# A change to a kernel

A Trainium2 kernel in Tile. Each change is traced through the code before it is run; then its result is given, and at the end why.

## The inputs

From the reference program:

~~~python
D_MODEL = 1024
BATCH = 1
SEQ = 512
DEPTH = 1
GRID_W = 64
CTX_LEN = 256
D_CONV = 1024
CONV_WIDTH = 31
N_HEADS = 8
QK_NOPE = 128
QK_ROPE = 64
V_DIM = 128
Q_LORA = 384
KV_LORA = 256
ROPE_THETA = 10000.0
Q_BLOCK = 128
ATTN_SCALE = (QK_NOPE + QK_ROPE) ** -0.5
D_FF = ((8 * D_MODEL // 3 + 255) // 256) * 256
EPS = 1e-6
_OFF_Q = 2 * D_CONV
_OFF_KV = _OFF_Q + Q_LORA
_OFF_KR = _OFF_KV + KV_LORA
_OFF_GATE = _OFF_KR + QK_ROPE
D_IN = _OFF_GATE + 2 * D_MODEL
kernel_name = "hybrid_conformer_mla_dit_block"
_first_inputs = setup_inputs
_narrow_inputs = setup_inputs
~~~

The reference program's inputs, by name, type and shape:

~~~text
x: float32 [1, 512, 1024]
c: float32 [1, 1024]
ctx: float32 [1, 256, 1024]
c_ctx: float32 [1024]
w_mod: float32 [1, 1024, 6144]
b_mod: float32 [1, 6144]
g_mix: float32 [1, 1024]
g_ffn: float32 [1, 1024]
w_in: float32 [1, 1024, 4800]
g_q: float32 [1, 384]
g_kv: float32 [1, 256]
w_uq: float32 [1, 384, 1536]
w_ukv: float32 [1, 256, 2048]
w_o_mla: float32 [1, 1024, 1024]
w_dw: float32 [1, 31, 1024]
b_dw: float32 [1, 1024]
ln_g: float32 [1, 1024]
ln_b: float32 [1, 1024]
w_pw: float32 [1, 1024, 1024]
w_out: float32 [1, 1024, 1024]
w_13: float32 [1, 1024, 5632]
w_2: float32 [1, 2816, 1024]
g_final: float32 [1024]
~~~

## The kernel

This version passes the check below.

~~~python
import itertools
from contextlib import ExitStack, contextmanager
import numpy as np
import concourse.bass as bass
import concourse.tile as tile
from concourse import mybir
from concourse._compat import with_exitstack
F32 = mybir.dt.float32
F32R = mybir.dt.float32r
AF = mybir.ActivationFunctionType
ALU = mybir.AluOpType
AX = mybir.AxisListType
ET = mybir.EngineType
PSUM = bass.MemoryType.PSUM
P = 128
D = 1024
KD = D // P
S = 512
C = 256
H = 8
TAPS = 31
PAD = TAPS // 2
FF = 2816
KF = FF // P
EPS = 1e-6
TAPS_LATER = 3000
WB = 512
GA = 4
CA = (0, 2, 3, 3, 3, 3, 3, 3)
CB = (6, 5, 5, 5, 5, 5, 5, 8)
G1 = (1, 3, 3, 3, 3, 3, 3, 3)
POOL_LO = (1, 2, 3)
G2 = (6, 5)
NB0 = 2
NB1 = 7
W_BUFS = 6
CQ = 4
CONV1 = 18
LO_P = (1, 1, 0)
WK_AT = (1, 4)
MODS = (3, 3, 3)
MCOLS = (2, 4, 7)
POOL_TAPS = (31, 0, 31, 0, 31, 0, 31, 0)
PE_KC = (2, 2, 2, 2, 2, 2, 2, 2)
WARM = (34, 9, 3)
SCALE = (128 + 64) ** -0.5
VEC = {}
_off = 0
for _n, _w in (("c", 8), ("cc", 8), ("b_mod", 48), ("g_mix", 8), ("g_ffn", 8), ("g_q", 3), ("g_kv", 2),
               ("b_dw", 8), ("ln_g", 8), ("ln_b", 8), ("g_final", 8), ("w_dw", 8 * TAPS)):
    VEC[_n] = (_off, _off + _w)
    _off += _w
NVEC = _off
@with_exitstack
def block_kernel(ctx: ExitStack, tc: tile.TileContext, I, out):
    nc = tc.nc
    pe, act, dve, pool, sp = nc.tensor, nc.scalar, nc.vector, nc.gpsimd, nc.sync
    cp = ctx.enter_context(tc.tile_pool(name="cp", bufs=1))
    wp = ctx.enter_context(tc.tile_pool(name="wp", bufs=3))
    ap = ctx.enter_context(tc.tile_pool(name="ap", bufs=60))
    tp = ctx.enter_context(tc.tile_pool(name="tp", bufs=3))
    sm = ctx.enter_context(tc.tile_pool(name="sm", bufs=4))
    bp = ctx.enter_context(tc.tile_pool(name="bp", bufs=4))
    pp = ctx.enter_context(tc.tile_pool(name="pp", bufs=1, space=PSUM))
    count = [0]
    def nm(s):
        count[0] += 1
        return f"{s}{count[0]}"
    @contextmanager
    def later(offset):
        tc.cur_priority += offset
        yield
        tc.cur_priority -= offset
    def slot(dt=F32, n=512):
        return ap.tile([P, n], dt, tag="act", name=nm("a"))
    def temp(n=512, dt=F32):
        return tp.tile([P, n], dt, tag="tmp", name=nm("t"))
    def small(n, tag="sm"):
        return sm.tile([P, n], F32, tag=f"{tag}{n}", name=nm("s"))
    def pair():
        return (bp.tile([P, 512], F32R, tag="ph", name=nm("ph"), bufs=3),
                bp.tile([P, 512], F32R, tag="pl", name=nm("pl"), bufs=3))
    def split_scaled(src, hi, lo):
        act.activation(hi, src, AF.Copy, scale=SCALE)
        dve.scalar_tensor_tensor(out=lo, in0=src, scalar=SCALE, in1=hi.bitcast(F32), op0=ALU.mult, op1=ALU.subtract)
    def split(src, hi, lo):
        act.copy(hi, src)
        dve.tensor_tensor(out=lo, in0=src, in1=hi.bitcast(F32), op=ALU.subtract)
    def load_w(src, n=1024):
        raw = wp.tile([P, n], F32, tag="wr", name=nm("wr"))
        sp.dma_start(out=raw, in_=src)
        return raw
    def w_slots(n):
        return tuple([wp.tile([P, WB], F32R, tag=t, name=nm(t), bufs=W_BUFS)[:, 0:min(WB, n - a)] for a in range(0, n, WB)]
                     for t in ("wh", "wl"))
    def wc(tiles, o, n=P):
        return tiles[o // WB][:, o % WB:o % WB + n]
    def w_hi(w, raw):
        for i, h in enumerate(w[0]):
            act.copy(h, raw[:, i * WB:i * WB + h.shape[-1]])
    def w_lo(w, raw, eng=None):
        for i, (h, l) in enumerate(zip(*w)):
            (eng or dve).tensor_tensor(out=l, in0=raw[:, i * WB:i * WB + h.shape[-1]], in1=h.bitcast(F32), op=ALU.subtract)
    def split_w(raw, n=1024, eng=None):
        w = w_slots(n)
        w_hi(w, raw)
        w_lo(w, raw, eng)
        return w
    def wtile(src, n=1024):
        return split_w(load_w(src, n), n)
    def mm3(ps, wh, wl, ah, al, first, last):
        pe.matmul(ps, lhsT=wh, rhs=ah, start=first, stop=False)
        pe.matmul(ps, lhsT=wh, rhs=al, start=False, stop=False)
        pe.matmul(ps, lhsT=wl, rhs=ah, start=False, stop=last)
    def gemm(ps, w, acts, sl=slice(None)):
        wh, wl = w
        n = len(acts)
        for k, (ah, al) in enumerate(acts):
            mm3(ps, wc(wh, k * P), wc(wl, k * P), ah[:, sl], al[:, sl], k == 0, k == n - 1)
    vec = cp.tile([P, NVEC], F32, name="vec")
    sp.dma_start(out=vec, in_=I["vec"])
    cst = cp.tile([P, 1152], F32, name="cst")
    ident, cos_t, sin_t = cst[:, 0:128], cst[:, 128:640], cst[:, 640:1152]
    stackr = cp.tile([P, 512], F32R, name="stackr")
    def v(name, i=None, n=1):
        a, b = VEC[name]
        return vec[:, a:b] if i is None else vec[:, a + i:a + i + n]
    ones = cp.tile([P, P], F32, name="ones")
    dve.memset(ones, 1.0)
    mhalf = cp.tile([P, 4], F32, name="mhalf")
    dve.memset(mhalf, -0.5)
    sc = cp.tile([P, 16], F32, name="sc")
    act.activation(sc, vec[:, 0:16], AF.Silu)
    bm1 = cp.tile([P, 16], F32, name="bm1")
    dve.tensor_scalar(out=bm1[:, 0:8], in0=v("b_mod", 8, 8), scalar1=1.0, scalar2=None, op0=ALU.add)
    dve.tensor_scalar(out=bm1[:, 8:16], in0=v("b_mod", 32, 8), scalar1=1.0, scalar2=None, op0=ALU.add)
    wdw = cp.tile([P, KD * TAPS], F32, name="wdw")
    dve.tensor_scalar(out=wdw, in0=v("w_dw"), scalar1=0.5, scalar2=None, op0=ALU.mult)
    modc = cp.tile([P, 32], F32, name="modc")
    def rstd_cols(ps, n, nb):
        var = small(nb, "var")
        dve.tensor_scalar(out=var, in0=ps, scalar1=1.0 / n, scalar2=EPS, op0=ALU.mult, op1=ALU.add)
        r = small(nb, "rst")
        pool.tensor_tensor(out=r, in0=var, in1=mhalf[:, 0:nb], op=ALU.pow)
        return r
    def spread(r, nb, psp):
        dg = temp(nb * P)
        dve.tensor_tensor(
            out=dg.rearrange("p (b j) -> p b j", b=nb),
            in0=ident.unsqueeze(1).to_broadcast([P, nb, P]),
            in1=r.unsqueeze(2).to_broadcast([P, nb, P]), op=ALU.mult)
        bc = psp(nb * P)
        pe.matmul(bc, lhsT=ones, rhs=dg, start=True, stop=True)
        return bc
    def colsum(ps, sq, nb, first, last):
        for b in range(nb):
            pe.matmul(ps[:, b:b + 1], lhsT=sq[:, b * P:(b + 1) * P], rhs=ones[:, 0:1],
                      start=first and b == 0, stop=last and b == nb - 1)
    def ps_x(n=512):
        return pp.tile([P, 512], F32, tag="x", name=nm("px"), bufs=4)[:, 0:n]
    def ps_s():
        return pp.tile([P, 1024], F32, tag="s", name=nm("ps"), bufs=2)
    hx = [(slot(F32R), slot(F32R)) for _ in range(KD)]
    def wide():
        return bp.tile([P, 768], F32, tag="p", name=nm("p"))
    def mod_steps(c, after, acc):
        acc += [slot(), slot()]
        for kc in range(8):
            for e in range(2):
                md = wide()[:, 0:512]
                dve.tensor_copy(out=md[:, 0:1], in_=after[:, 0:1])
                sp.dma_start(out=md, in_=I["w_mod25"][c, kc, :, e * 512:e * 512 + 512])
                if kc:
                    dve.scalar_tensor_tensor(out=acc[e], in0=md, scalar=sc[:, kc:kc + 1], in1=acc[e], op0=ALU.mult, op1=ALU.add)
                else:
                    dve.tensor_scalar(out=acc[e], in0=md, scalar1=sc[:, kc:kc + 1], scalar2=None, op0=ALU.mult)
                yield
    def mod_chunk(c, after):
        acc = []
        pump(mod_steps(c, after, acc), 99)
        return acc
    def mod_cols(c, acc):
        ps = ps_x(8)
        for i in range(8):
            pe.matmul(ps[:, i:i + 1], lhsT=acc[i // 4][:, (i % 4) * P:(i % 4 + 1) * P], rhs=ones[:, 0:1], start=True, stop=True)
        col = modc[:, c * 8:c * 8 + 8]
        dve.tensor_tensor(out=col, in0=ps, in1=bm1[:, 8:16] if c == 2 else v("b_mod", 16 + c * 8, 8), op=ALU.add)
        if c == 0:
            dve.tensor_scalar(out=col, in0=col, scalar1=0.5, scalar2=None, op0=ALU.mult)
        elif c == 2:
            dve.tensor_tensor(out=col, in0=col, in1=v("g_ffn", 0, 8), op=ALU.mult)
    xs, mods, wq, hcs, mcs = [], [], [], [], []
    def load_mod(k):
        t = [slot() for _ in range(4)]
        for j in range(4):
            sp.dma_start(out=t[j], in_=I["w_mod01"][k, :, 2 * j:2 * j + 2, :])
        mods.append(t)
        t = wide()
        sp.dma_start(out=t, in_=I["w_q"][k])
        wq.append(t)
    ab = (ps_s(), ps_s())
    accx = [ab[j // 2][:, (j % 2) * 512:(j % 2) * 512 + 512] for j in range(4)] + [ps_x(), ps_x()]
    tiny = ps_x
    def slab(k, kc):
        return mods[k][kc // 2][:, (kc % 2) * 256:(kc % 2) * 256 + 256]
    gm, sss = [], {}
    def gemv(k, a, b):
        if a == 0:
            gm.append(bp.tile([P, 512], F32, tag="ph", name=nm("gm"), bufs=3)[:, 0:256] if PE_KC[k] < 8 else None)
        for kc in range(a, min(b, 8 - PE_KC[k])):
            if kc == 0:
                dve.tensor_scalar(out=gm[k], in0=slab(k, kc), scalar1=sc[:, kc:kc + 1], scalar2=None, op0=ALU.mult)
            else:
                dve.scalar_tensor_tensor(out=gm[k], in0=slab(k, kc), scalar=sc[:, kc:kc + 1],
                                         in1=gm[k], op0=ALU.mult, op1=ALU.add)
    def mod_sum(k, m=None, n=0):
        ps = tiny(2)
        for j in range(2):
            ops = [(slab(k, kc), sc[:, kc:kc + 1]) for kc in range(8 - n, 8)]
            if m is not None:
                ops.append((m, ones[:, 0:1]))
            for i, (l, r) in enumerate(ops):
                pe.matmul(ps[:, j:j + 1], lhsT=l[:, j * P:(j + 1) * P], rhs=r, start=i == 0, stop=i == len(ops) - 1)
        return ps
    def warm(n):
        ps = tiny(P)
        for _ in range(n):
            pe.matmul(ps, lhsT=ones, rhs=ones, start=True, stop=True)
    def shift_scale(k, ps):
        ss = small(2, "ss")
        dve.tensor_scalar(out=ss[:, 0:1], in0=ps[:, 0:1], scalar1=v("b_mod", k), scalar2=None, op0=ALU.add)
        dve.tensor_scalar(out=ss[:, 1:2], in0=ps[:, 1:2], scalar1=bm1[:, k:k + 1], scalar2=v("g_mix", k),
                          op0=ALU.add, op1=ALU.mult)
        return ss
    def pump(it, n):
        for _ in range(n):
            if next(it, it) is it:
                break
    def ctx_steps():
        for k in range(KD):
            for kc in range(KD):
                act.activation(slab(k, kc), slab(k, kc), AF.Copy, scale=sc[:, 8 + kc:9 + kc])
                if kc == KD - 1:
                    ctx_sum(k)
                yield
    def ctx_sum(k):
        md = mods[k]
        for i, j in ((0, 1), (2, 3), (0, 2)):
            pool.tensor_tensor(out=md[i], in0=md[i], in1=md[j], op=ALU.add)
        if k % 2 == 0:
            mcs.append(slot())
        pool.tensor_tensor(out=mcs[-1][:, k % 2 * 256:k % 2 * 256 + 256], in0=md[0][:, 0:256], in1=md[0][:, 256:512], op=ALU.add)
    kva, qa, kvac, cw = [], [], [], []
    conv, o_t = [None] * KD, [None] * H
    def mm_steps(ps, w, acts):
        wh, wl = w
        n = len(acts)
        for k, (ah, al) in enumerate(acts):
            a_, b_ = wc(wh, k * P), wc(wl, k * P)
            for i, (l, r) in enumerate(((a_, ah), (a_, al), (b_, ah))):
                pe.matmul(ps, lhsT=l, rhs=r, start=k == 0 and i == 0, stop=k == n - 1 and i == 2)
                yield
    def conv_steps(i, wg=None, wa=None):
        u = bp.tile([P, S + 2 * PAD], F32, tag="u", name=nm("u"), bufs=4)
        yield u
        ps = ps_x()
        yield from mm_steps(ps, wg or wtile(I["w_in"][3 + KD + i]), hx)
        sg = temp()
        act.activation(sg, ps, AF.Tanh, scale=0.5)
        ps = ps_x()
        yield from mm_steps(ps, wa or wtile(I["w_in"][3 + i]), hx)
        pool.memset(u[:, 0:PAD], 0.0)
        pool.memset(u[:, PAD + S:], 0.0)
        dve.scalar_tensor_tensor(out=u[:, PAD:PAD + S], in0=sg, scalar=1.0, in1=ps, op0=ALU.add, op1=ALU.mult)
    def conv_taps(i, u):
        a = slot()
        conv[i] = a
        for j in range(TAPS):
            wcol = wdw[:, i * TAPS + j:i * TAPS + j + 1]
            on_pool = j >= TAPS - POOL_TAPS[i]
            if j == 0:
                (pool if on_pool else dve).tensor_scalar(
                    out=a, in0=u[:, 0:S], scalar1=wcol, scalar2=v("b_dw", i), op0=ALU.mult, op1=ALU.add)
            elif on_pool:
                t = bp.tile([P, S], F32, tag="tap", name=nm("tap"), bufs=1)
                pool.tensor_tensor(out=t, in0=u[:, j:j + S], in1=wcol.to_broadcast([P, S]), op=ALU.mult)
                pool.tensor_tensor(out=a, in0=a, in1=t, op=ALU.add)
            else:
                dve.scalar_tensor_tensor(out=a, in0=u[:, j:j + S], scalar=wcol, in1=a, op0=ALU.mult, op1=ALU.add)
    def evac(ps, n=512):
        h, l = slot(F32R), slot(F32R)
        split(ps, h, l)
        return h, l
    vt = {}
    def prep_v(wh, wl, g):
        tiles = []
        for j in range(3):
            ps = ps_x()
            for b in range(2):
                tb = 2 * j + b
                for k in range(2):
                    ah, al = kva[k] if tb < 4 else kvac[k]
                    o = (tb if tb < 4 else tb - 4) * P
                    dst = ps[:, b * 256:(b + 1) * 256]
                    rh, rl = wc(wh, k * 256, 256), wc(wl, k * 256, 256)
                    pe.matmul(dst, lhsT=ah[:, o:o + P], rhs=rh, start=k == 0, stop=False)
                    pe.matmul(dst, lhsT=ah[:, o:o + P], rhs=rl, start=False, stop=False)
                    pe.matmul(dst, lhsT=al[:, o:o + P], rhs=rh, start=False, stop=k == 1)
            tiles.append(evac(ps))
        vt[g] = tiles
    kt = {}
    def prep_kx(wh, wl, base):
        ps = ps_x()
        for k in range(2):
            o = base + k * P
            mm3(ps, wc(wh, o), wc(wl, o), kva[k][0], kva[k][1], k == 0, k == 1)
        return evac(ps)
    def prep_kc(wh, wl, base, h, kx):
        ps = ps_x(C)
        for k in range(2):
            o = base + k * P
            mm3(ps, wc(wh, o), wc(wl, o), kvac[k][0], kvac[k][1], k == 0, k == 1)
        kc = slot(F32R)
        split(ps, kc[:, 0:C], kc[:, C:2 * C])
        kt[h] = (kx, (kc[:, 0:C], kc[:, C:2 * C]))
    qn, qs = {}, {}
    def prep_qn(wh, wl, h):
        ps = ps_x()
        for k in range(3):
            mm3(ps, wc(wh, k * P), wc(wl, k * P), qa[k][0], qa[k][1], k == 0, k == 2)
        qn[h] = slot(F32R), slot(F32R)
        split_scaled(ps, *qn[h])
    def prep_qr(wh, wl):
        ps = ps_x()
        for k in range(3):
            o = 384 + k * P
            mm3(ps, wc(wh, o), wc(wl, o), qa[k][0], qa[k][1], k == 0, k == 2)
        return rope_split(rope_ts(ps))
    def rope_ts(ps):
        ts = []
        for tab in (cos_t, sin_t):
            t = temp()
            dve.tensor_tensor(out=t, in0=ps, in1=tab, op=ALU.mult)
            ts.append(t)
        return ts
    def rope_split(ts):
        o = []
        for t in ts:
            o.append(pair())
            split(t, *o[-1])
        return o
    def rope_sum(ps, terms, e):
        for i, hl in enumerate(terms):
            o = (2 * e + i) * P
            for j, x in enumerate(hl):
                pe.matmul(ps, lhsT=stackr[:, o:o + P], rhs=x, start=i + j == 0, stop=i + j == 2)
    def stack_q(h, terms):
        ps = ps_x()
        rope_sum(ps, terms, h % 2)
        t = slot(F32R)
        act.activation(t, ps, AF.Copy, scale=SCALE)
        dve.scalar_tensor_tensor(out=t[64:128, :], in0=ps[64:128, :], scalar=SCALE, in1=t[64:128, :].bitcast(F32),
                                 op0=ALU.mult, op1=ALU.subtract)
        qs[h] = t
    def prep(h):
        o = h % 2 * D
        n = 640 if o else D
        w = wtile(I["w_uq"][h // 2, :, o:o + n], n)
        if o:
            prep_qn(*w, h)
            kx = prep_kx(*w, n - 256)
            prep_kc(*w, n - 256, h, kx)
            return
        terms = prep_qr(*w)
        prep_qn(*w, h)
        kx = prep_kx(*w, n - 256)
        prep_kc(*w, n - 256, h, kx)
        stack_q(h, terms)
        prep_v(*wtile(I["w_uv"][h // 2], 512), h // 2)
        stack_q(h + 1, terms)
    def scores(h, qb):
        qh, ql = qn[h]
        (kxh, kxl), (kch, kcl) = kt[h]
        s = ps_s()
        q0 = qb * P
        for i, (l, rx_, rc_) in enumerate((
                (qh, kxh, kch), (qh, kxl, kcl), (ql, kxh, kch),
                (qs[h], krh, krc[:, 0:C]), (qs[h], krl, krc[:, C:2 * C]))):
            pe.matmul(s[:, 0:512], lhsT=l[:, q0:q0 + P], rhs=rx_, start=i == 0, stop=i == 4)
            pe.matmul(s[:, 512:768], lhsT=l[:, q0:q0 + P], rhs=rc_, start=i == 0, stop=i == 4)
        nmx = small(1, "nmx")
        dve.reduce_max(nmx, s[:, 0:768], axis=AX.X, negate=True)
        p = wide()
        den = small(1, "den")
        act.activation(p, s[:, 0:768], AF.Exp, bias=nmx, accum_out=den)
        r = small(1, "r")
        dve.reciprocal(r, den)
        act.activation(p, p, AF.Copy, scale=r)
        return p
    def attend(h, ps_):
        g, e = h // 2, h % 2
        po = ps_x()
        for kb in range(6):
            pt = ps_x()
            for qb in range(4):
                pe.transpose(pt[:, qb * P:(qb + 1) * P], ps_[qb][:, kb * P:(kb + 1) * P], ident)
            ph, pl = pair()
            split(pt, ph, pl)
            vh, vl = vt[g][kb // 2]
            o = (kb % 2) * 256 + e * P
            mm3(po, vh[:, o:o + P], vl[:, o:o + P], ph, pl, kb == 0, kb == 5)
        a = slot()
        act.copy(a, po)
        o_t[h] = a
    def gate_w(i, after=None):
        raw = wp.tile([P, D], F32, tag="wr", name=nm("wr"))
        if after is not None:
            act.copy(raw[:, 0:1], after[:, 0:1])
        sp.dma_start(out=raw, in_=I["w_in"][i])
        return split_w(raw)
    def gate(i, after=None, w=None):
        w = w or gate_w(i, after)
        ps = ps_x()
        gemm(ps, w, hx)
        t = slot()
        act.activation(t, ps, AF.Tanh, scale=0.5)
        return t
    sg_mla = [None] * KD
    def gate_mla(i, after=None, w=None):
        sg_mla[i] = gate(19 + KD + i, after, w)
    with tc.manual_schedule(engines={ET.PE, ET.DVE, ET.Activation, ET.Pool, ET.SP}):
        for k in range(KD):
            t = slot()
            sp.dma_start(out=t, in_=I["xT"][:, k, :])
            xs.append(t)
        load_mod(0)
        sp.dma_start(out=ident, in_=I["cst"][:, 0:128])
        load_mod(1)
        load_mod(2)
        load_mod(3)
        ssq = slot()
        for k in range(KD):
            sq = ssq if k == 0 else temp()
            act.activation(sq, xs[k], AF.Square)
            if k:
                dve.tensor_tensor(out=ssq, in0=ssq, in1=sq, op=ALU.add)
        warm(WARM[0])
        st = tiny(4)
        colsum(st, ssq, 4, True, True)
        warm(WARM[1])
        w = w_slots(768)
        w_hi(w, wq[0])
        gemv(0, 0, GA)
        r = rstd_cols(st, D, 4)
        w_lo(w, wq[0], pool)
        gemv(0, GA, 8)
        ps = mod_sum(0, gm[0], PE_KC[0])
        bc = spread(r, 4, tiny)
        warm(WARM[2])
        rx = slot()
        ctx_it = ctx_steps()
        for k in range(KD):
            nxt = k + 1 < KD
            if k + 4 < KD:
                load_mod(k + 4)
            if k == 1:
                cs = [slot() for _ in range(4)]
                for j in range(4):
                    sp.dma_start(out=cs[j], in_=I["ctxT"][:, j, :])
                ctxs = [cs[i // 2][:, (i % 2) * C:(i % 2) * C + C] for i in range(KD)]
            if k == 3:
                sp.dma_start(out=cst[:, 128:1152], in_=I["cst"][:, 128:1152])
                mats = slot()
                sp.dma_start(out=mats, in_=I["cst"][:, 1152:1664])
            if k == 4:
                load_c = [load_w(I["w_in"][3 + o]) for o in (KD, 0, KD + 1, 1)]
            pump(ctx_it, CA[k])
            if nxt:
                gemv(k + 1, 0, G1[k])
            ss = shift_scale(k, ps)
            if nxt:
                gemv(k + 1, G1[k], 3)
            hh, hl = hx[k]
            t = temp()
            dve.scalar_tensor_tensor(out=t, in0=xs[k], scalar=ss[:, 1:2], in1=rx if k else bc, op0=ALU.mult, op1=ALU.mult)
            act.activation(hh, t, AF.Identity, bias=ss[:, 0:1])
            if k == 0:
                act.copy(rx, bc)
            if nxt:
                w2 = w_slots(768)
                w_hi(w2, wq[k + 1])
                gemv(k + 1, 3, G2[k > 0])
            dve.scalar_tensor_tensor(out=hl, in0=t, scalar=ss[:, 0:1], in1=hh.bitcast(F32), op0=ALU.add, op1=ALU.subtract)
            if nxt:
                gemv(k + 1, G2[k > 0], 8)
            if nxt:
                w_lo(w2, wq[k + 1], pool if k + 1 in POOL_LO else dve)
            if k >= KD - 2:
                cw.append(split_w(load_c[k - KD + 2]))
            pump(ctx_it, CB[k])
            for j in range(6):
                pe.matmul(accx[j], lhsT=wc(w[0], j * P), rhs=hh, start=k == 0, stop=False)
            if nxt:
                ps = mod_sum(k + 1, gm[k + 1], PE_KC[k + 1])
            for j in range(6):
                pe.matmul(accx[j], lhsT=wc(w[1], j * P), rhs=hh, start=False, stop=False)
            for j in range(6):
                pe.matmul(accx[j], lhsT=wc(w[0], j * P), rhs=hl, start=False, stop=k == KD - 1)
            if nxt:
                w = w2
        def squares(srcs, n):
            o = []
            for p_ in srcs:
                sq = slot(n=n)
                act.activation(sq, p_, AF.Square)
                o.append(sq)
            return o
        def added(o):
            for sq in o[1:]:
                dve.tensor_tensor(out=o[0], in0=o[0], in1=sq, op=ALU.add)
            return o[0]
        def diag(r, n):
            dg = slot(n=n)
            dve.tensor_tensor(
                out=dg.rearrange("p (b j) -> p b j", b=n // P),
                in0=ident.unsqueeze(1).to_broadcast([P, n // P, P]),
                in1=r.unsqueeze(2).to_broadcast([P, n // P, P]), op=ALU.mult)
            return dg
        def bcast(dg, n):
            bc = tiny(n)
            pe.matmul(bc, lhsT=ones, rhs=dg, start=True, stop=True)
            o = slot(n=n)
            act.copy(o, bc)
            return o
        def latent_t(srcs, g, bc, dst, n):
            ts = []
            for i, s_ in enumerate(srcs):
                t = slot(n=n)
                dve.scalar_tensor_tensor(out=t, in0=s_, scalar=v(g, i), in1=bc, op0=ALU.mult, op1=ALU.mult)
                act.copy(dst[i][0], t)
                ts.append(t)
            return ts
        def latent_lo(ts, dst):
            for i, t in enumerate(ts):
                dve.tensor_tensor(out=dst[i][1], in0=t, in1=dst[i][0].bitcast(F32), op=ALU.subtract)
        for n_, lst in ((2, kva), (3, qa)):
            for _ in range(n_):
                lst.append((slot(F32R), slot(F32R)))
        krh, krl = slot(F32R), slot(F32R)
        krc = slot(F32R)
        for _ in range(2):
            h_ = slot(F32R)
            kvac.append((h_[:, 0:C], h_[:, C:2 * C]))
        def ctx_mods(a, b):
            for k in range(a, b):
                m = mcs[k // 2][:, k % 2 * 256:k % 2 * 256 + 256]
                for j in range(2):
                    pe.matmul(pm[:, j * 8 + k:j * 8 + k + 1], lhsT=m[:, j * P:(j + 1) * P], rhs=ones[:, 0:1], start=True, stop=True)
        misc = tiny()
        st_kv, st_q, st_c, st_c2, pm = misc[:, 0:4], misc[:, 4:8], misc[:, 8:10], misc[:, 10:12], misc[:, 16:32]
        steps = conv_steps(0, cw[0], cw[1])
        u0 = next(steps)
        pump(steps, 5)
        kq = squares(accx[2:4], S)
        qq = squares([accx[5], accx[0], accx[1]], S)
        q2 = slot()
        act.copy(q2, accx[5])
        colsum(st_kv, added(kq), 4, True, True)
        r_kv = rstd_cols(st_kv, 256, 4)
        qs_ = added(qq)
        tk = rope_ts(accx[4])
        dg_kv = diag(r_kv, S)
        tk = rope_split(tk)
        act.copy(stackr, mats)
        cw += [w_slots(D)]
        w_hi(cw[2], load_c[2])
        cq = squares(ctxs[:CQ], C)
        pump(steps, 6)
        colsum(st_q, qs_, 4, True, True)
        r_q = rstd_cols(st_q, 384, 4)
        pump(steps, 6)
        bc_kv = bcast(dg_kv, S)
        cq += squares(ctxs[CQ:], C)
        for sq in cq[1:]:
            pool.tensor_tensor(out=cq[0], in0=cq[0], in1=sq, op=ALU.add)
        dg_q = diag(r_q, S)
        rope_sum(accx[4], tk, 0)
        act.copy(krh, accx[4])
        dve.tensor_tensor(out=krl, in0=accx[4], in1=krh.bitcast(F32), op=ALU.subtract)
        pump(steps, 5)
        w_lo(cw[2], load_c[2])
        latent_lo(latent_t(accx[2:4], "g_kv", bc_kv, kva, S), kva)
        bc_q = bcast(dg_q, S)
        for k in range(0, KD, 2):
            ctx_mods(k, k + 2)
            pump(steps, 3)
        load_w8 = [load_w(I["w_in"][1]), load_w(I["w_in"][2]), load_w(I["w_uq"][0, :, 0:D]), load_w(I["w_in"][0]),
                   load_w(I["w_uv"][0], 512)]
        tq = latent_t([accx[0], accx[1], q2], "g_q", bc_q, qa, S)
        pump(steps, 2)
        colsum(st_c, cq[0], 2, True, True)
        r_c = rstd_cols(st_c, D, 2)
        ssc = small(16, "ssc")
        dve.tensor_tensor(out=ssc[:, 0:8], in0=pm[:, 0:8], in1=v("b_mod", 0, 8), op=ALU.add)
        dve.tensor_tensor(out=ssc[:, 8:16], in0=pm[:, 8:16], in1=bm1[:, 0:8], op=ALU.add)
        dve.tensor_tensor(out=ssc[:, 8:16], in0=ssc[:, 8:16], in1=v("g_mix", 0, 8), op=ALU.mult)
        dg_c = diag(r_c, C)
        latent_lo(tq, qa)
        cw += [split_w(load_c[3], D, pool if LO_P[0] else dve)]
        pump(steps, 10)
        rc = bcast(dg_c, C)
        pump(steps, 99)
        steps = conv_steps(1, cw[2], cw[3])
        u1 = next(steps)
        pump(steps, 24)
        ts, wk = [], []
        for k in range(KD + 1):
            if k < KD:
                t = temp(C)
                dve.scalar_tensor_tensor(out=t, in0=ctxs[k], scalar=ssc[:, 8 + k:9 + k], in1=rc, op0=ALU.mult, op1=ALU.mult)
                hc = slot(F32R)
                hcs.append((hc[:, 0:C], hc[:, C:2 * C]))
                act.activation(hcs[k][0], t, AF.Identity, bias=ssc[:, k:k + 1])
                ts.append(t)
            if k:
                dve.scalar_tensor_tensor(out=hcs[k - 1][1], in0=ts[k - 1], scalar=ssc[:, k - 1:k], in1=hcs[k - 1][0].bitcast(F32),
                                         op0=ALU.add, op1=ALU.subtract)
            if k in WK_AT:
                wk.append(split_w(load_w8[len(wk)], D, pool if LO_P[1 + len(wk)] else dve))
        pump(steps, CONV1)
        pkv = ps_x()
        for j in range(2):
            gemm(pkv[:, j * C:(j + 1) * C], wk[j], hcs)
        wu = split_w(load_w8[2])
        kq = squares([pkv[:, 0:C], pkv[:, C:2 * C]], C)
        pump(steps, 5)
        colsum(st_c2, added(kq), 2, True, True)
        r_c2 = rstd_cols(st_c2, 256, 2)
        wkr = split_w(load_w8[3])
        dg_c = diag(r_c2, C)
        pump(steps, 99)
        terms = prep_qr(*wu)
        prep_qn(*wu, 0)
        bc_c = bcast(dg_c, C)
        pkr = ps_x(C)
        gemm(pkr, wkr, hcs)
        latent_lo(latent_t([pkv[:, 0:C], pkv[:, C:2 * C]], "g_kv", bc_c, kvac, C), kvac)
        wv = split_w(load_w8[4], 512)
        split(pkr, krc[:, 0:C], krc[:, C:2 * C])
        stack_q(0, terms)
        kx = prep_kx(*wu, 768)
        stack_q(1, terms)
        prep_kc(*wu, 768, 0, kx)
        prep_v(*wv, 0)
    with later(TAPS_LATER):
        conv_taps(0, u0)
        conv_taps(1, u1)
    for h in range(H):
        pr = [scores(h, qb) for qb in range(2)]
        if h < 6:
            it = conv_steps(h + 2)
            u = next(it)
            pump(it, 24)
        pr += [scores(h, qb) for qb in range(2, 4)]
        if h < 6:
            pump(it, 99)
            with later(TAPS_LATER):
                conv_taps(h + 2, u)
        if h + 1 < H:
            prep(h + 1)
        if h == 6:
            gate_mla(0, o_t[4])
        if h == 7:
            gate_mla(1, o_t[5])
            gate_mla(2, o_t[5])
        attend(h, pr)
    for i in range(3, KD):
        gate_mla(i, o_t[6])
    if True:
        maccs = [[], [], []]
        mods_it = itertools.chain(*(mod_steps(i, o_t[7], maccs[i]) for i in range(3)))
        tot = slot()
        for i in range(1, KD):
            dve.tensor_tensor(out=tot, in0=conv[0] if i == 1 else tot, in1=conv[i], op=ALU.add)
        sg_conv = [gate(19 + i, o_t[6]) for i in range(2)]
        mean = ps_x()
        pe.matmul(mean, lhsT=ones, rhs=tot, start=True, stop=True)
        ssq = slot()
        for i in range(KD):
            dve.scalar_tensor_tensor(out=conv[i], in0=mean, scalar=-1.0 / D, in1=conv[i], op0=ALU.mult, op1=ALU.add)
            sq = temp() if i else ssq
            act.activation(sq, conv[i], AF.Square)
            if i:
                dve.tensor_tensor(out=ssq, in0=ssq, in1=sq, op=ALU.add)
        for i in range(2, 7):
            sg_conv.append(gate(19 + i, o_t[6]))
            pump(mods_it, MODS[0])
        st = ps_x(4)
        colsum(st, ssq, 4, True, True)
        sg_conv.append(gate(19 + 7, o_t[6]))
        oa = []
        for h in range(H):
            a, b = slot(F32R), slot(F32R)
            split(o_t[h], a, b)
            oa.append((a, b))
        bc = spread(rstd_cols(st, D, 4), 4, ps_x)
        yc = []
        for i in range(KD):
            dve.tensor_tensor(out=conv[i], in0=conv[i], in1=bc, op=ALU.mult)
            t = temp()
            act.activation(t, conv[i], AF.Silu, bias=v("ln_b", i), scale=v("ln_g", i))
            a, b = slot(F32R), slot(F32R)
            split(t, a, b)
            yc.append((a, b))
        m1 = []
        for i in range(KD):
            w = wtile(I["w_o"][i])
            ps = ps_x()
            gemm(ps, w, oa)
            dve.scalar_tensor_tensor(out=sg_mla[i], in0=sg_mla[i], scalar=1.0, in1=ps, op0=ALU.add, op1=ALU.mult)
            m1.append(sg_mla[i])
            pump(mods_it, MODS[1])
        mg = []
        for i in range(KD):
            w = wtile(I["w_pw"][i])
            ps = ps_x()
            gemm(ps, w, yc)
            t = sg_conv[i]
            dve.scalar_tensor_tensor(out=t, in0=t, scalar=1.0, in1=ps, op0=ALU.add, op1=ALU.mult)
            dve.tensor_tensor(out=t, in0=t, in1=m1[i], op=ALU.add)
            a, b = slot(F32R), slot(F32R)
            split(t, a, b)
            mg.append((a, b))
            pump(mods_it, MODS[2])
            if i in MCOLS:
                mod_cols(MCOLS.index(i), maccs[MCOLS.index(i)])
        HALF = (slice(0, 256), slice(256, 512))
        x2 = []
        sq2 = slot()
        ssqs = [sq2[:, 0:256], sq2[:, 256:512]]
        def out_tile(i, ps, sl, hf):
            dve.scalar_tensor_tensor(out=x2[i][:, sl], in0=ps, scalar=modc[:, i:i + 1], in1=x2[i][:, sl], op0=ALU.mult, op1=ALU.add)
            for q in hf:
                sq = temp(256)
                act.activation(sq, x2[i][:, HALF[q]], AF.Square)
                if i == 0:
                    dve.tensor_copy(out=ssqs[q], in_=sq)
                else:
                    dve.tensor_tensor(out=ssqs[q], in0=ssqs[q], in1=sq, op=ALU.add)
        for i in range(KD):
            t = slot() if i < 5 else bp.tile([P, S + 2 * PAD], F32, tag="u", name=nm("x2"), bufs=4)[:, 0:S]
            act.copy(t[:, 0:1], m1[0][:, 0:1])
            sp.dma_start(out=t, in_=I["xT"][:, i, :])
            x2.append(t)
        for i in range(5):
            ps = ps_x()
            gemm(ps, wtile(I["w_out"][i]), mg)
            out_tile(i, ps, slice(0, 512), (0, 1))
        wo = {i: wtile(I["w_out"][i]) for i in (5, 6, 7)}
        hx2 = [(slot(F32R), slot(F32R)) for _ in range(KD)]
        gt = []
        def glu(pa, pb):
            a = temp()
            act.activation(a, pa, AF.Silu)
            t = temp()
            dve.tensor_tensor(out=t, in0=pb, in1=a, op=ALU.mult)
            h, l = pair() if len(gt) >= KF - 3 else (slot(F32R), slot(F32R))
            split(t, h, l)
            gt.append((h, l))
        def half(i, q, hooks={}):
            ps = ps_x(256)
            wh, wl = wo[i]
            for k in range(KD):
                if k in hooks:
                    hooks[k]()
                mm3(ps, wc(wh, k * P), wc(wl, k * P), mg[k][0][:, HALF[q]], mg[k][1][:, HALF[q]], k == 0, k == KD - 1)
            return ps
        def half_out(i, q, ps):
            sl = HALF[q]
            dve.scalar_tensor_tensor(out=x2[i][:, sl], in0=ps, scalar=modc[:, i:i + 1], in1=x2[i][:, sl], op0=ALU.mult, op1=ALU.add)
            sq = temp(256)
            act.activation(sq, x2[i][:, sl], AF.Square)
            if i < 7:
                dve.tensor_tensor(out=ssqs[q], in0=ssqs[q], in1=sq, op=ALU.add)
            return sq
        st, bcs, dgs, sq7 = [None, None], [None, None], [None, None], [None, None]
        def n_part(q):
            st[q] = ps_x(2)
            colsum(st[q], ssqs[q], 2, True, False)
        def n_sum(q):
            colsum(st[q], sq7[q], 2, False, True)
        def n_diag(q, r):
            dgs[q] = temp(256)
            dve.tensor_tensor(
                out=dgs[q].rearrange("p (b j) -> p b j", b=2),
                in0=ident.unsqueeze(1).to_broadcast([P, 2, P]),
                in1=r.unsqueeze(2).to_broadcast([P, 2, P]), op=ALU.mult)
        def n_bcast(q):
            bcs[q] = ps_x(256)
            pe.matmul(bcs[q], lhsT=ones, rhs=dgs[q], start=True, stop=True)
        pend = []
        def n_lo():
            if pend:
                q, k, t = pend.pop()
                hh, hl = hx2[k]
                dve.scalar_tensor_tensor(out=hl[:, HALF[q]], in0=t, scalar=modc[:, 8 + k:9 + k], in1=hh[:, HALF[q]].bitcast(F32),
                                         op0=ALU.add, op1=ALU.subtract)
        def n_hx(q, *ks):
            sl = HALF[q]
            for k in ks:
                t = temp(256)
                dve.scalar_tensor_tensor(out=t, in0=x2[k][:, sl], scalar=modc[:, 16 + k:17 + k], in1=bcs[q], op0=ALU.mult, op1=ALU.mult)
                act.activation(hx2[k][0][:, sl], t, AF.Identity, bias=modc[:, 8 + k:9 + k])
                n_lo()
                pend.append((q, k, t))
        def mm_half(ps, w, k, q):
            mm3(ps[:, HALF[q]], wc(w[0], k * P), wc(w[1], k * P), hx2[k][0][:, HALF[q]], hx2[k][1][:, HALF[q]], k == 0, k == KD - 1)
        raw = [load_w(I["w_13"][j]) for j in (0, KF, 1)]
        w13 = [w_slots(D) for _ in range(3)]
        with tc.manual_schedule(engines={ET.PE, ET.DVE, ET.Activation, ET.Pool}):
            half_out(5, 0, half(5, 0))
            half_out(6, 0, half(6, 0))
            ps = half(7, 0, {6: lambda: n_part(0)})
            sq7[0] = half_out(7, 0, ps)
            ps = half(5, 1, {4: lambda: n_sum(0)})
            r = rstd_cols(st[0], D, 2)
            n_diag(0, r)
            half_out(5, 1, ps)
            w_hi(w13[0], raw[0])
            w_lo(w13[0], raw[0], pool)
            ps = half(6, 1, {NB0: lambda: n_bcast(0)})
            n_hx(0, 0, 1)
            half_out(6, 1, ps)
            w_hi(w13[1], raw[1])
            w_lo(w13[1], raw[1], pool)
            n_hx(0, 2, 3)
            ps = half(7, 1, {6: lambda: n_part(1)})
            sq7[1] = half_out(7, 1, ps)
            n_hx(0, 4, 5)
            pa = ps_s()
            pb = ps_s()
            for k in range(KD):
                if k == 4:
                    n_sum(1)
                    r = rstd_cols(st[1], D, 2)
                    w_hi(w13[2], raw[2])
                    w_lo(w13[2], raw[2], pool)
                    n_hx(0, 6, 7)
                    n_diag(1, r)
                    n_lo()
                if k == NB1:
                    n_bcast(1)
                for j in range(2):
                    mm_half(pa[:, j * 512:j * 512 + 512], w13[j], k, 0)
            n_hx(1, *range(KD))
            n_lo()
            for k in range(KD):
                mm_half(pb, w13[2], k, 0)
            for k in range(KD):
                for j in range(2):
                    mm_half(pa[:, j * 512:j * 512 + 512], w13[j], k, 1)
            for k in range(KD):
                mm_half(pb, w13[2], k, 1)
        glu(pa[:, 0:512], pa[:, 512:1024])
        gemm(pb[:, 512:1024], wtile(I["w_13"][KF + 1]), hx2)
        glu(pb[:, 0:512], pb[:, 512:1024])
        for j in range(2, KF):
            ps = ps_s()
            pab = [ps[:, 0:512], ps[:, 512:1024]]
            for e, o in enumerate((j, KF + j)):
                w = wtile(I["w_13"][o])
                gemm(pab[e], w, hx2)
            glu(*pab)
            if j == 4:
                macc = mod_chunk(3, x2[0])
            if j == 14:
                mod_cols(3, macc)
        sq2 = slot()
        ssqs = [sq2[:, 0:256], sq2[:, 256:512]]
        PARTS = ((0, 8), (8, 16), (16, 22))
        def ff_tile(i, ps, sl, hf):
            dve.scalar_tensor_tensor(out=x2[i][:, sl], in0=ps, scalar=modc[:, 24 + i:25 + i], in1=x2[i][:, sl], op0=ALU.mult, op1=ALU.add)
            for q in hf:
                sq = temp(256)
                act.activation(sq, x2[i][:, HALF[q]], AF.Square)
                if i == 0:
                    dve.tensor_copy(out=ssqs[q], in_=sq)
                else:
                    dve.tensor_tensor(out=ssqs[q], in0=ssqs[q], in1=sq, op=ALU.add)
        def w_2(i):
            return [wtile(I["w_2"][i, :, a * P:b * P], (b - a) * P) for a, b in PARTS]
        def w2_gemm(ps, ws, sl, hooks={}):
            for (a, b), (wh, wl) in zip(PARTS, ws):
                for k in range(a, b):
                    if k in hooks:
                        hooks[k]()
                    o = (k - a) * P
                    mm3(ps, wc(wh, o), wc(wl, o), gt[k][0][:, sl], gt[k][1][:, sl], k == 0, k == KF - 1)
        for i in range(KD - 1):
            ps = ps_x()
            w2_gemm(ps, w_2(i), slice(0, 512))
            ff_tile(i, ps, slice(0, 512), (0, 1))
        ws = w_2(KD - 1)
        i = KD - 1
        st, dg, xg = [None, None], [None, None], [slot() for _ in range(KD)]
        def f_part(q):
            st[q] = ps_x(2)
            colsum(st[q], ssqs[q], 2, True, False)
        def f_sum(q, sq):
            colsum(st[q], sq, 2, False, True)
            r = rstd_cols(st[q], D, 2)
            dg[q] = temp(256)
            dve.tensor_tensor(
                out=dg[q].rearrange("p (b j) -> p b j", b=2),
                in0=ident.unsqueeze(1).to_broadcast([P, 2, P]),
                in1=r.unsqueeze(2).to_broadcast([P, 2, P]), op=ALU.mult)
        def f_out(q):
            sl = HALF[q]
            bc = ps_x(256)
            pe.matmul(bc, lhsT=ones, rhs=dg[q], start=True, stop=True)
            for k in range(0, KD, 2):
                t = slot()
                for e in range(2):
                    dve.tensor_tensor(out=t[:, HALF[e]], in0=xg[k + e][:, sl], in1=bc, op=ALU.mult)
                if k < KD - 2:
                    sp.dma_start(out=out[k:k + 2, :, sl].rearrange("k p s -> p k s"), in_=t.rearrange("p (k s) -> p k s", k=2))
                else:
                    for e in range(2):
                        sp.dma_start(out=out[k + e, :, sl], in_=t[:, HALF[e]])
        def f_tile(ps, q):
            sl = HALF[q]
            dve.scalar_tensor_tensor(out=x2[i][:, sl], in0=ps, scalar=modc[:, 24 + i:25 + i], in1=x2[i][:, sl], op0=ALU.mult, op1=ALU.add)
            sq = temp(256)
            act.activation(sq, x2[i][:, sl], AF.Square)
            act.activation(xg[i][:, sl], x2[i][:, sl], AF.Copy, scale=v("g_final", i))
            return sq
        with tc.manual_schedule(engines={ET.PE, ET.DVE, ET.Activation, ET.Pool}):
            ps = ps_x(256)
            w2_gemm(ps, ws, HALF[0])
            sq = f_tile(ps, 0)
            for k in range(KD - 1):
                act.activation(xg[k], x2[k], AF.Copy, scale=v("g_final", k))
            ps = ps_x(256)
            w2_gemm(ps, ws, HALF[1], {1: lambda: f_part(0), 4: lambda: f_sum(0, sq), 11: lambda: f_out(0), 18: lambda: f_part(1)})
            f_sum(1, f_tile(ps, 1))
            f_out(1)
def _rope_consts():
    f32 = np.float32
    t = np.arange(S)
    inv = (f32(10000.0) ** (-np.arange(0, 32, 2, dtype=f32) / f32(32))).astype(f32)
    tab = np.zeros((P, 1664), f32)
    for r in range(P):
        pos = (t // 64 if r % 64 < 32 else t % 64).astype(f32)
        ang = (pos * inv[r % 16]).astype(f32)
        tab[r, 128:640] = np.cos(ang)
        tab[r, 640:1152] = np.sin(ang) if r % 32 < 16 else -np.sin(ang)
    tab[:, 0:128] = np.eye(P, dtype=f32)
    i = np.arange(P)
    for e in range(2):
        src = 64 * e + i % 64
        for j, row in enumerate((src, src ^ 16)):
            tab[row, 1152 + (2 * e + j) * P + i] = 1.0
    return tab
def _cols(a):
    a = np.asarray(a).reshape(-1, P)
    return a.T
def _tiles(w):
    k, n = w.shape
    return np.ascontiguousarray(w.reshape(k // P, P, n // P, P).transpose(2, 1, 0, 3)).reshape(n // P, P, k)
def _layout(i):
    i = {n: np.asarray(a) for n, a in i.items()}
    w_in = i["w_in"][0]
    a, g, q, kv, kr, gc, gm = np.split(w_in, [1024, 2048, 2432, 2688, 2752, 3776], axis=1)
    w_q = np.concatenate([q[:, :256], kv, kr, kr, q[:, 256:]], axis=1)
    uq = i["w_uq"][0].reshape(3, P, 4, 2, 192)
    ukv = i["w_ukv"][0].reshape(2, P, H, 2, P)
    qn = uq[..., :P].transpose(3, 2, 1, 0, 4).reshape(2, 4, P, 384)
    qr = uq[..., P:].transpose(2, 1, 0, 3, 4).reshape(4, P, 384)
    uk = ukv[:, :, :, 0].transpose(2, 1, 0, 3).reshape(4, 2, P, 256)
    mod = i["w_mod"][0].reshape(KD, P, 6, KD, P)
    o = {
        "xT": i["x"][0].T.reshape(KD, P, S).transpose(1, 0, 2),
        "ctxT": i["ctx"][0].T.reshape(4, 2, P, C).transpose(2, 0, 1, 3).reshape(P, 4, 2 * C),
        "cst": _rope_consts(),
        "vec": np.concatenate([
            _cols(i["c"]), _cols(i["c_ctx"]), _cols(i["b_mod"]), _cols(i["g_mix"]), _cols(i["g_ffn"]),
            _cols(i["g_q"]), _cols(i["g_kv"]), _cols(i["b_dw"]), _cols(i["ln_g"]), _cols(i["ln_b"]),
            _cols(i["g_final"]),
            i["w_dw"][0].reshape(TAPS, KD, P).transpose(2, 1, 0).reshape(P, KD * TAPS)], axis=1),
        "w_mod01": mod[:, :, 0:2].transpose(3, 1, 0, 2, 4).reshape(KD, P, KD, 256),
        "w_mod25": mod[:, :, 2:6].transpose(2, 0, 1, 3, 4).reshape(4, KD, P, D),
        "w_q": w_q.reshape(KD, P, 768),
        "w_in": _tiles(np.concatenate([kr, kr, kv, a, g, gc, gm], axis=1)),
        "w_uq": np.concatenate([qn[0], qr, uk[:, 0], qn[1], uk[:, 1]], axis=2),
        "w_uv": ukv[:, :, :, 1].reshape(2, P, 4, 256).transpose(2, 1, 0, 3).reshape(4, P, 512),
        "w_o": _tiles(i["w_o_mla"][0]),
        "w_pw": _tiles(i["w_pw"][0]),
        "w_out": _tiles(i["w_out"][0]),
        "w_13": _tiles(i["w_13"][0]),
        "w_2": _tiles(i["w_2"][0]),
    }
    return {n: np.ascontiguousarray(x) for n, x in o.items()}
SHAPES = {
    "xT": (P, KD, S), "ctxT": (P, 4, 2 * C), "cst": (P, 1664), "vec": (P, NVEC),
    "w_mod01": (KD, P, KD, 256), "w_mod25": (4, KD, P, D), "w_q": (KD, P, 768), "w_in": (35, P, D),
    "w_uq": (4, P, 1664), "w_uv": (4, P, 512), "w_o": (KD, P, D), "w_pw": (KD, P, D), "w_out": (KD, P, D),
    "w_13": (2 * KF, P, D), "w_2": (KD, P, FF),
}
def program():
    import concourse.bacc as bacc
    nc = bacc.Bacc("TRN2", target_bir_lowering=False, num_devices=1)
    ins = {n: nc.dram_tensor(f"in_{n}_dram", s, F32, kind="ExternalInput").ap() for n, s in SHAPES.items()}
    out = nc.dram_tensor("out_0_dram", (KD, P, S), F32, kind="ExternalOutput").ap()
    with tile.TileContext(nc) as tc:
        block_kernel(tc, ins, out)
    return nc
def kernel(**inputs):
    from concourse.bass_utils import run_bass_kernel_spmd
    arrays = {f"in_{n}_dram": a for n, a in _layout(inputs).items()}
    r = run_bass_kernel_spmd(program(), [arrays], core_ids=[0])
    got = r.results[0]["out_0_dram"]
    return np.ascontiguousarray(got.reshape(D, S).T).reshape(1, S, D)
~~~

## The check

Each version is built for the chip and then run in the instruction-level simulator with its race detector on. The run must end, and the outputs must be finite and agree with the reference within bounds. A version can fail by a data race, a semaphore race, a deadlock, NaN or inf, wrong values, a read of memory that it has not written, or a refusal by the build. The simulator fills memory that was never written with NaN and refuses most reads of bytes that still belong to an earlier tile. Tile gives a tile its slot at its first write; tiles of one tag take their slots in the order in which the code first writes them, while other ready work may be reordered; a deadlock over slots is found when the kernel is built. The race detector takes semaphore waits and drains, with what follows from them, as order. Queue order serves between TensorE's matmuls and transposes, except in the row-tile case below; on another engine it does not order a compute instruction's write after an earlier compute instruction's read, whatever the distance. It also counts as data races, when nothing orders them, two engines on one PSUM bank and 32-partition quadrant, reads included; two matmuls from different row tiles of one tiling mode into one bank and quadrant; and two Pool instructions in which different Q7 cores both read or both write the same 16 partitions, the cores being counted from each operand's start partition. A wait on an engine's compute instruction covers its earlier compute instructions. Most reads of SBUF or PSUM bytes last written under another tensor's name are refused, padding included.

## Change 1, to the kernel above

~~~diff
--- before.py
+++ after.py
@@ -40,7 +40,7 @@
 WK_AT = (1, 4)
 MODS = (3, 3, 3)
 MCOLS = (2, 4, 7)
-POOL_TAPS = (31, 0, 31, 0, 31, 0, 31, 0)
+DVE_TILES = (1, 4, 7)
 PE_KC = (2, 2, 2, 2, 2, 2, 2, 2)
 WARM = (34, 9, 3)
 SCALE = (128 + 64) ** -0.5
@@ -57,7 +57,7 @@
     pe, act, dve, pool, sp = nc.tensor, nc.scalar, nc.vector, nc.gpsimd, nc.sync
     cp = ctx.enter_context(tc.tile_pool(name="cp", bufs=1))
     wp = ctx.enter_context(tc.tile_pool(name="wp", bufs=3))
-    ap = ctx.enter_context(tc.tile_pool(name="ap", bufs=60))
+    ap = ctx.enter_context(tc.tile_pool(name="ap", bufs=61))
     tp = ctx.enter_context(tc.tile_pool(name="tp", bufs=3))
     sm = ctx.enter_context(tc.tile_pool(name="sm", bufs=4))
     bp = ctx.enter_context(tc.tile_pool(name="bp", bufs=4))
@@ -157,7 +157,9 @@
             pe.matmul(ps[:, b:b + 1], lhsT=sq[:, b * P:(b + 1) * P], rhs=ones[:, 0:1],
                       start=first and b == 0, stop=last and b == nb - 1)
     def ps_x(n=512):
-        return pp.tile([P, 512], F32, tag="x", name=nm("px"), bufs=4)[:, 0:n]
+        return pp.tile([P, 512], F32, tag="x", name=nm("px"), bufs=3)[:, 0:n]
+    def ps_c():
+        return pp.tile([P, 512], F32, tag="c", name=nm("pc"))
     def ps_s():
         return pp.tile([P, 1024], F32, tag="s", name=nm("ps"), bufs=2)
     hx = [(slot(F32R), slot(F32R)) for _ in range(KD)]
@@ -199,7 +201,7 @@
         sp.dma_start(out=t, in_=I["w_q"][k])
         wq.append(t)
     ab = (ps_s(), ps_s())
-    accx = [ab[j // 2][:, (j % 2) * 512:(j % 2) * 512 + 512] for j in range(4)] + [ps_x(), ps_x()]
+    accx = [ab[j // 2][:, (j % 2) * 512:(j % 2) * 512 + 512] for j in range(4)] + [ps_x(), ps_c()]
     tiny = ps_x
     def slab(k, kc):
         return mods[k][kc // 2][:, (kc % 2) * 256:(kc % 2) * 256 + 256]
@@ -275,18 +277,21 @@
     def conv_taps(i, u):
         a = slot()
         conv[i] = a
+        acc = ps_c() if i in DVE_TILES else a
         for j in range(TAPS):
             wcol = wdw[:, i * TAPS + j:i * TAPS + j + 1]
-            on_pool = j >= TAPS - POOL_TAPS[i]
-            if j == 0:
-                (pool if on_pool else dve).tensor_scalar(
-                    out=a, in0=u[:, 0:S], scalar1=wcol, scalar2=v("b_dw", i), op0=ALU.mult, op1=ALU.add)
-            elif on_pool:
-                t = bp.tile([P, S], F32, tag="tap", name=nm("tap"), bufs=1)
-                pool.tensor_tensor(out=t, in0=u[:, j:j + S], in1=wcol.to_broadcast([P, S]), op=ALU.mult)
+            src = u[:, j:j + S]
+            if i in DVE_TILES:
+                if j == 0:
+                    dve.tensor_scalar(out=acc, in0=src, scalar1=wcol, scalar2=v("b_dw", i), op0=ALU.mult, op1=ALU.add)
+                else:
+                    dve.scalar_tensor_tensor(out=a if j == TAPS - 1 else acc, in0=src, scalar=wcol, in1=acc, op0=ALU.mult, op1=ALU.add)
+            elif j == 0:
+                act.activation(a, src, AF.Identity, scale=wcol, bias=v("b_dw", i))
+            else:
+                t = bp.tile([P, S], F32, tag="tap", name=nm("tap"), bufs=3)
+                act.activation(t, src, AF.Copy, scale=wcol)
                 pool.tensor_tensor(out=a, in0=a, in1=t, op=ALU.add)
-            else:
-                dve.scalar_tensor_tensor(out=a, in0=u[:, j:j + S], scalar=wcol, in1=a, op0=ALU.mult, op1=ALU.add)
     def evac(ps, n=512):
         h, l = slot(F32R), slot(F32R)
         split(ps, h, l)
@@ -527,7 +532,7 @@
                 in1=r.unsqueeze(2).to_broadcast([P, n // P, P]), op=ALU.mult)
             return dg
         def bcast(dg, n):
-            bc = tiny(n)
+            bc = ps_c()[:, 0:n]
             pe.matmul(bc, lhsT=ones, rhs=dg, start=True, stop=True)
             o = slot(n=n)
             act.copy(o, bc)
@@ -1008,7 +1013,7 @@
 }
 def program():
     import concourse.bacc as bacc
-    nc = bacc.Bacc("TRN2", target_bir_lowering=False, num_devices=1)
+    nc = bacc.Bacc("TRN2", target_bir_lowering=False, num_devices=1, dynamic_dma_scratch_size=2048)
     ins = {n: nc.dram_tensor(f"in_{n}_dram", s, F32, kind="ExternalInput").ap() for n, s in SHAPES.items()}
     out = nc.dram_tensor("out_0_dram", (KD, P, S), F32, kind="ExternalOutput").ap()
     with tile.TileContext(nc) as tc:
~~~

### Trace

1. The hunks in order.
- a. `POOL_TAPS` gives way to `DVE_TILES = (1, 4, 7)`.
- b. Pool `ap`, tag "act": 60 to 61 slots of 2048 B per partition.
- c. PSUM tag "x": 4 to 3 slots. New tag "c" with one slot (`pp` has `bufs=1`).
- d. `accx[5]` moves from "x" to "c".
- e. `conv_taps`: tiles 1, 4, 7 accumulate on DVE in a "c" tile. The others use ACT products and Pool adds. Tag "tap" goes from 1 to 3 slots.
- f. `bcast` writes "c" instead of "x".
- g. `dynamic_dma_scratch_size=2048`.

2. PSUM space. Before: "s" 2×2 banks plus "x" 4, total 8. After: 4 + 3 + 1 = 8 banks, which is the number the Trainium skill's page "PSUM — Partial Sum Buffer" gives per partition. It fits exactly.

3. SBUF bytes per partition, after the change.
- cp: `vec` 365×4 = 1460, padded 1472; `cst` 4608; `stackr` 2048; `ones` 512; `mhalf` 32; `sc` 64; `bm1` 64; `wdw` 992; `modc` 128. Sum 9920.
- wp: "wr" 3×4096 = 12288; "wh" and "wl" 12×2048 = 24576.
- ap: 61×2048 = 124928. tp: 6144.
- sm: tags var4, rst4, var2, rst2, ss2, nmx1, den1, r1 at 4×32 each, ssc16 at 4×64. Sum 1280.
- bp: "ph" and "pl" 12288; "p" 12288; "u" 4×2176 = 8704; "tap" 6144.

Total 218560, against 212416 before. The page "SBUF — State Buffer" gives 229376 active less a 16384 scratch, about 208 KiB, which holds the old total with about 400 B spare. With a 2048 scratch, about 222 KiB remain, about 8600 B above the need. How the builder treats that argument is not printed. Every `dma_start` is on `sp`, and HWDGE uses no SBUF descriptor ring, so the smaller ring has no user.

4. The k loop with three "x" slots. Before, `accx[4]` and `accx[5]` pinned two of four, leaving two. Now `accx[4]` pins one of three from its first write at k=0, leaving two. Ahead of that write: `warm` tile, `st`, `warm`, `ps` (mod_sum 0), `bc`, `warm`. `st` is read by `rstd_cols` before `mod_sum(0)`. `ps` and `bc` are live when the third `warm` takes the third slot, and that tile has no reader. `shift_scale(0, ps)` and `act.copy(rx, bc)` are written ahead of the `accx` matmuls at k=0, so `accx[4]` and `mod_sum(1)` find slots. From k=1 to k=6 each `ps` dies at `shift_scale(k, ps)` before `mod_sum(k + 1)`. No cycle here.

5. Tag "c" in the manual block, one slot: `accx[5]`, `bc_kv`, `bc_q`, `rc`, `bc_c`. Is `accx[5]` free before `bcast(dg_kv, S)`? Its readers are `squares([accx[5], ...])` and `act.copy(q2, accx[5])`, both earlier; `latent_t` uses `q2`. Each `bc` is released by its own `act.copy(o, bc)`. The single slot passes along cleanly.

6. Tag "x" after the loop. Live: `accx[4]`, the gate `ps` of conv 0 (first `pump(steps, 5)`), `misc` (first written at `colsum(st_kv, ...)`). That is three. Pumps 5+6+6+5 = 22, then +3 gives 25, which runs Tanh and the first matmul of the second `ps`. `accx[4]` was last read by the `krl` line, earlier. Then 9+2+10 and `pump(99)` finish conv 0. Conv 1: `pump(steps, 24)` fills the gate `ps` beside `misc`. `pump(CONV1)` runs Tanh and opens the second `ps`. `pkv` makes three: `misc`, conv `ps`, `pkv`. After `rstd_cols(st_c2)` and `pump(99)`, `misc` and the conv `ps` are done. `prep_qr` and `prep_qn` take two slots and are evacuated at once. `pkr` joins `pkv`; `bc_c` now sits in "c". The remaining calls evacuate their own tiles. The count never needs a fourth.

7. The head loop. Gate `ps` (24 matmuls), Tanh, second `ps`, read by the `u` line. `prep` takes one tile at a time. `attend` holds `po` over six `pt` tiles, each freed by `split(pt, ph, pl)`, and needs two slots. `conv_taps` takes no "x" slot. "c" is wanted by tiles 1, 4 and 7 in turn, each freed at tap 30, which depends only on `u` and an "act" slot.

8. DVE taps, tile 1. j=0 writes `acc` [128, 512] fp32 in PSUM in full before j=1 reads it. j=1..29: `in0` in SBUF, `in1=acc` in PSUM, which is one PSUM tensor input with a 4-byte write, both legal by the PSUM page. j=30 reads `u[:, 30:542]`, within 542 columns, and writes `a`. Only DVE touches the bank; the earlier readers of the slot precede its release, which Tile turns into waits.

9. ACT and Pool taps, tile 0. j=0: Identity computes `wcol*src + b_dw`, the same as before. j=1..30: Copy with a pointer `scale`, then Pool adds over 128 partitions from partition 0 in SBUF only, so each core keeps its own 16. ACT computes scale×input in fp32, and the order of additions is unchanged. "tap" slots cycle ACT write, Pool read; the fourth write waits on the first add, which waits only on earlier taps. The removed lines carried no waits of their own.

10. Tail before the second manual block. `mean` is live with gates 0 and 1 written earlier; its readers need no further slot. `st` waits for `rstd_cols` while gate 7 takes another slot; `bc` is written only after that read. `mod_cols` is evacuated at once. Enough.

11. Second manual block, "x" in order: A=half(5,0), B=half(6,0), C=half(7,0), st0 (hook at k=6, while C is open), D=half(5,1). A and B are read by `half_out` before C opens; C before D opens. `rstd_cols(st[0])` frees st0, `half_out(5, 1)` frees D. E=half(6,1) opens, bcs0 comes at k=2, and `half_out(6, 1)` frees E. F=half(7,1) opens, st1 comes at k=6: live are bcs0, F, st1, exactly three. E's reader precedes F in code, so st1 gets its slot. `half_out(7, 1)` frees F. `n_hx(0, 6, 7)` ends bcs0 at k=4, before `n_bcast(1)` at k=7. No deadlock.

12. Last manual block: ps0, ps1, st0 (hook 1), `bc` (hook 11), st1 (hook 18), final `bc`. `f_tile(ps, 0)` reads ps0 before ps1 opens. At hook 11 ps1 is live and st0 was read at hook 4. At hook 18 ps1, `bc` and st1 make at most three. The final `bc` follows the reads of ps1 and st1. Banks are reused sooner, but `misc` and `st` groups keep their `start` flags unchanged, and two live tiles never share a bank.

13. Weighing. No certain fault was found. PSUM fits at 8 banks, SBUF fits by about 8600 B if the scratch argument takes effect, and "x" peaks at three. The riskiest new access is the single "c" slot taken by `bcast(dg_kv, S)` after `accx[5]`, closed by `act.copy(q2, accx[5])`. The remaining risk is a slot cycle in the freely scheduled head loop, where deferred taps hold "u", "tap" and "act" slots; no such cycle follows from the printed lines. The forecast is a pass.

Verdict before the run: it passes the check (chance of passing: 77 in 100).

### Result

The version deadlocked.

~~~text
DeadlockException: Deadlock detected!
Tile a931_3792 (needed by I-3794, InstTensorTensor from kernel.py::88) is waiting for a slot of tag 'act' of pool 'ap' (bufs=61); all of that tag's slots are held by a10_101, a11_102, a12_103, a13_104, a14_105, a15_106, a16_107, a171_809, a172_810, a173_811, a174_812, a175_813, a176_814, a177_815, a178_816, a179_817, a180_818, a181_819, a182_820, a183_821, a184_822, a185_823, a1_92, a2_93, a322_1402, a353_1494, a389_1679, a3_94, a452_1889, a487_2043, a4_95, a573_2348, a5_96, a608_2502, a642_2653, a677_2807, a6_97, a734_2993, a735_2994, a737_3010, a738_3011, a740_3027, a741_3028, a763_3112, a79 [cut]
Tile px938_3816 (needed by I-3817, InstMatmult from kernel.py::411) is waiting for a slot of tag 'x' of pool 'pp' (bufs=3); all of that tag's slots are held by px929_3778, px932_3795, px934_3803.
Tile p956_3891 (needed by I-3893, InstActivation from kernel.py::400) is waiting for a slot of tag 'p' of pool 'bp' (bufs=4); all of that tag's slots are held by p864_3491, p869_3510, p881_3565, p886_3584.
Tile ps964_3916 (needed by I-3917, InstMatmult from kernel.py::394) is waiting for a slot of tag 's' of pool 'pp' (bufs=2); all of that tag's slots are held by ps954_3878, ps959_3897.
If the tiles on a line above must be live at the same time, raise bufs= for their tag or give some of them another tag.
  line 1025, in kernel: r = run_bass_kernel_spmd(program(), [arrays], core_ids=[0])
  line 1019, in program: with tile.TileContext(nc) as tc:
~~~

## Trying a fix

Step 7 counted "x" tiles but not what delays their release. Counting names places the stall at head 5: `px929`, `a930`, `a931` are the last `evac` of `prep_v` for head 6, `px932` is `stack_q(7, terms)`, `px934` is `po` of `attend(5)`, `px938` its second `pt`. Live "act": hx 16, latents and rotary keys 15, `conv` 8, `o_t` 5, `vt[2]` 6, head 6's `qn`, `kt`, `qs` 6, `vt[3]` 5: 61. The list is cut, so its last members are likely only. `px929` waits on `a931`, `px932` on the slot after it, and `attend(5)`, which would free `vt[2]`, finds no "x" slot. `bufs=3` set it off; a fourth slot let `pt` cycle. PSUM is full, so "act" must hold `a931` and `stack_q`'s tile: 63.

~~~diff
--- before.py
+++ after.py
@@ -58,5 +58,5 @@
     cp = ctx.enter_context(tc.tile_pool(name="cp", bufs=1))
     wp = ctx.enter_context(tc.tile_pool(name="wp", bufs=3))
-    ap = ctx.enter_context(tc.tile_pool(name="ap", bufs=61))
+    ap = ctx.enter_context(tc.tile_pool(name="ap", bufs=63))
     tp = ctx.enter_context(tc.tile_pool(name="tp", bufs=3))
     sm = ctx.enter_context(tc.tile_pool(name="sm", bufs=4))
~~~

With 63 slots both evacuations finish before `attend(5)` frees anything, so `px929` and `px932` leave "x" and `pt` can cycle beside `po`. Its own output comes after the last use of `vt[2]`. Two slots add 4096 B: 222656 in all, about 4500 under the limit, if the scratch argument takes effect. Head 6 starts from 58 live tiles and `scores(6)` frees six without "x". A later stall or a race that this one hid remains the main risk. Chance of passing: 77 in 100.

The patched version passed the check.

The run confirms that two more "act" slots cure the stall, with the change kept whole. That "act" "must hold `a931` and `stack_q`'s tile: 63" is false: by the code 62 suffice, since `a931` alone frees `px929` for `pt`; no run with 62 is printed. The last held names were inferred from the count. The cost is 4096 B per partition. The patched version was not run on a chip.

## Why change 1 failed

The rule comes from the code and the message: a PSUM tile is held until its evacuation gets an SBUF slot. So an "act" shortage also takes "x" slots away from the attention that would end the shortage. In the kernel before the change the fourth "x" slot likely served `pt` (inferred, no run isolates it), and `vt[2]` came free pair by pair as `mm3(po, ...)` advanced.

On a chip. The build stops while the instructions are being ordered, so no program exists and nothing reaches a chip.

The trace in hindsight. Step 7 went wrong with "`prep` takes one tile at a time". It assumed that every evacuation finds an "act" slot at once. No step counted live "act" tiles; step 3 summed only their bytes.

The printed code allows the count. `prep(h + 1)` stands before `attend(h, pr)`, so `vt[3]` is written while `vt[2]` is still unread by head 5, and the lists `hx`, `conv` and `o_t` stay live past the loop.

Step 13 is false in "'x' peaks at three" and in "no such cycle follows from the printed lines". It suspected the head loop and named "act" slots, but blamed the deferred taps; their eight `conv` tiles are only a part of the load, and neither "u" nor "tap" appears in the printed message. The "c" slot it called riskiest stands unchanged in the patched version, which passes. The byte sums of step 3 recount correctly.

To carry over. When a change removes a slot from a PSUM tag, count the live tiles of the SBUF tag that its evacuations write, at the fullest loop trip. Each evacuation that waits pins a PSUM slot, and the code that frees SBUF tiles must still find its own PSUM slots.
